# A change to a kernel

A Trainium2 kernel in Tile for eight cores. Each change is traced through the code before it is run; then its result is given, and at the end why.

## The inputs

From the reference program:

~~~python
D_MODEL = 1024
BATCH = 1
SEQ = 1024
DEPTH = 2
CHUNK = 64
Q_BLOCK = 128
HEAD_DIM = 64
ROPE_THETA = 10000.0
EPS = 1e-6
N_HEADS_TOTAL = D_MODEL // HEAD_DIM
SB_HEADS = N_HEADS_TOTAL // 4
SB_WIDTH = SB_HEADS * HEAD_DIM
SW_HEADS = N_HEADS_TOTAL // 2
SW_KV_HEADS = SW_HEADS // 4
SW_WINDOW = 128
SW_WINDOW_CHUNKS = SW_WINDOW // CHUNK
SW_WIDTH = SW_HEADS * HEAD_DIM
ML_HEADS = N_HEADS_TOTAL // 4
ML_NOPE = HEAD_DIM
ML_ROPE = HEAD_DIM // 2
ML_V = HEAD_DIM
ML_Q_RANK = D_MODEL // 4
ML_KV_RANK = D_MODEL // 8
ML_WIDTH = ML_HEADS * ML_V
MIX_WIDTH = SB_WIDTH + SW_WIDTH + ML_WIDTH
D_FF = 4 * D_MODEL
IN_SB = 3 * SB_WIDTH
IN_SW = SW_WIDTH + 2 * SW_KV_HEADS * HEAD_DIM
IN_ML = ML_Q_RANK + ML_KV_RANK + ML_ROPE
IN_WIDTH = IN_SB + IN_SW + IN_ML
kernel_name = "hybrid_stickbreak_swa_mla_block"
_drawn_inputs = setup_float32
def setup_float32(seed: int = 0) -> dict:
    key = jax.random.key(0)
    ks = jax.random.split(key, 16)
    def nrm(k, shape, scale):
        return jax.random.normal(k, shape, jnp.float32) * scale
    def gain(k, shape):
        return 1.0 + 0.02 * jax.random.normal(k, shape, jnp.float32)
    return {
        "x": nrm(ks[0], (BATCH, SEQ, D_MODEL), 1.0),
        "attn_norm": gain(ks[1], (DEPTH, D_MODEL)),
        "w_in": nrm(ks[2], (DEPTH, D_MODEL, IN_WIDTH), D_MODEL ** -0.5),
        "mla_q_norm": gain(ks[3], (DEPTH, ML_Q_RANK)),
        "mla_kv_norm": gain(ks[4], (DEPTH, ML_KV_RANK)),
        "w_mla_uq": nrm(ks[5], (DEPTH, ML_Q_RANK, ML_HEADS * (ML_NOPE + ML_ROPE)), ML_Q_RANK ** -0.5),
        "w_mla_ukv": nrm(ks[6], (DEPTH, ML_KV_RANK, ML_HEADS * (ML_NOPE + ML_V)), ML_KV_RANK ** -0.5),
        "sink_logits": nrm(ks[7], (DEPTH, SW_HEADS), 0.5),
        "group_norm": gain(ks[8], (DEPTH, MIX_WIDTH)),
        "w_out": nrm(ks[9], (DEPTH, MIX_WIDTH, D_MODEL), MIX_WIDTH ** -0.5),
        "mlp_norm": gain(ks[10], (DEPTH, D_MODEL)),
        "w_mlp_in": nrm(ks[11], (DEPTH, D_MODEL, D_FF), D_MODEL ** -0.5),
        "w_mlp_out": nrm(ks[12], (DEPTH, D_FF, D_MODEL), D_FF ** -0.5),
        "final_norm": gain(ks[13], (D_MODEL,)),
    }
def setup_float32(seed=0):
    import zlib
    import numpy as np
    out = dict(_drawn_inputs(seed))
    spreads = {}
    factors = {'mla_q_norm': 8.0,
     'mla_kv_norm': 4.655,
     'sink_logits': 8.0,
     'group_norm': 3.171,
     'mlp_norm': 3.036,
     'final_norm': 2.711}
    for name, (base, spread) in spreads.items():
        noise = np.random.default_rng([zlib.crc32(name.encode()), seed]).standard_normal(out[name].shape)
        drawn = base * np.exp(spread * noise) if base else spread * noise
        out[name] = __import__('jax').numpy.asarray(drawn.astype(out[name].dtype))
    for name, factor in factors.items():
        out[name] = (out[name] * factor).astype(out[name].dtype)
    return out
def setup_inputs():
    return {k: jnp.asarray(v).astype(jnp.bfloat16) for k, v in setup_float32(0).items()}
~~~

## The kernel

This version passes the check below. Parts that the changes do not touch are left out, as marked.

~~~python
import numpy as np
import ml_dtypes
import concourse.bass as bass
from concourse import mybir
BF = mybir.dt.bfloat16
F32 = mybir.dt.float32
HF = mybir.dt.float16
AF = mybir.ActivationFunctionType
OP = mybir.AluOpType
AX = mybir.AxisListType
EPS = 1e-6
ALL = ("core_a", "core_b", "hbm")
GROUPS = [list(range(8))]
NEG = -30000.0
L = 2
# ... lines 16 to 22 left out
def _const_tables():
    i = np.arange(128)
    ident = np.eye(128)
# ... lines 26 to 38 left out
    common = np.concatenate([ident, negtri, perm128, permml], axis=1)
    half = []
    for h in range(2):
        k = np.arange(128)[:, None]
        q = np.arange(64)[None, :]
        sb = np.where(k < 64 * h + q, 0.0, NEG)
# ... lines 45 to 47 left out
        ml = np.where(kc <= lim, 0.0, NEG)
        half.append(np.concatenate([sb, ml], axis=1))
# ... lines 50 to 58 left out
    cml = np.concatenate([np.ones((64, 1024)), c, c, np.zeros((32, 1024))])
    sml = np.concatenate([np.zeros((64, 1024)), s, s, np.zeros((32, 1024))])
    rope = np.stack([csw, ssw, cml, sml], axis=1)
    rope = rope.reshape(128, 4, 8, 128).transpose(2, 0, 1, 3).reshape(8 * 128, 512)
    return common, half, rope
def kernel(tc, ins, outs):
# ... lines 65 to 74 left out
        def __getattr__(self, name):
            fn = getattr(self.eng, name)
            def call(*a, **k):
                i = fn(*a, **k)
                if pinned[0]:
                    tc.keep_in_program_order(i)
                return i
            return call
    V, S, T, G = Ordered(nc.vector), Ordered(nc.scalar), Ordered(nc.tensor), nc.gpsimd
    with tc.sbuf_pool(name="const", bufs=1) as cp, tc.sbuf_pool(name="wts", bufs=1) as wp, \
            tc.sbuf_pool(name="act", bufs=1) as ap, tc.sbuf_pool(name="tmp", bufs=1) as tp, tc.sbuf_pool(name="tmp2", bufs=2) as tp2, \
            tc.psum_pool(name="ps", bufs=1) as pp:
        def warm(n, to):
            for _ in range(n):
# ... lines 89 to 103 stand in the diff
        gst = cp.tile([64, 128], BF, name="gst")
        nc.vector.memset(gst[:], 0.0)
        sink1 = cp.tile([1, 2], BF, name="sink1")
        with tc.issue_after(exp_set[0].ins):
            gsa = cp.tile([16, 128], BF, name="gsa")
            nc.scalar.dma_start(out=gsa[:], in_=ins["attn_norm"].rearrange("l (k p) -> (l k) p", p=128))
            for r0, nm, pat in ((48, "mla_q_norm", "l (k p) -> (l k) p"), (52, "mla_kv_norm", "l (k p) -> (l k) p"),
                                (16, "mlp_norm", "l (k p) -> (l k) p"), (32, "group_norm", "l (k p) -> (l k) p"), (56, "final_norm", "(k p) -> k p")):
# ... lines 112 to 117 stand in the diff
        rope = cp.tile([128, 4, 128], HF, name="rope")
        pid = nc.gpsimd.partition_id()
        hsel = pid % 2
# ... lines 121 to 126 stand in the diff
            tc.add_manual_dep(a.ins, b.ins.name, NS, reason="order")
        def act_exp(*a, **k):
            i = S.activation(*a, **k)
            after(i, exp_set[0])
            return i
        SY = mybir.DependencyInfo(mybir.DependencyClass.Sync, mybir.DependencyReason.DATA)
        def load(out, in_, src=None):
            d = nc.sync.dma_start(out=out, in_=in_)
            if src is not None:
                tc.add_manual_dep(d.ins, src.ins.name, SY, reason="prefetch order")
        def alloc_in():
            l = len(Wml)
            Wml.append(wp.tile([128, 8, 416], BF, tag="wml", name=f"wml{l}"))
            Wsb.append(wp.tile([128, 8, 768], BF, tag="wsb", name=f"wsb{l}"))
            Wsw.append(wp.tile([128, 8, 768], BF, tag="wsw", name=f"wsw{l}"))
            Wuq.append(wp.tile([128, 2, 384], BF, tag="wuq", name=f"wuq{l}"))
            Wukv.append(wp.tile([128, 512], BF, tag="wukv", name=f"wukv{l}"))
        def chunks_in(l):
            wv = ins["w_in"][l].rearrange("(k p) n -> p k n", p=128)
            out = []
            for k0 in (0, 4):
                out.append([(Wml[l][:, k0:k0 + 4, :], wv[:, k0:k0 + 4, 1536:1952])])
            out.append([(Wuq[l][:], ins["w_mla_uq"][l].rearrange("(k p) n -> p k n", p=128)), (Wukv[l][:], ins["w_mla_ukv"][l])])
            for t, lo in ((Wsb[l], 0), (Wsw[l], 768)):
                for k0 in (0, 4):
                    out.append([(t[:, k0:k0 + 4, :], wv[:, k0:k0 + 4, lo:lo + 768])])
            return out
        def chunks_out(l):
            Wo.append(wp.tile([128, 8, 1024], BF, tag="wo", name=f"wo{l}"))
            W1.append(wp.tile([128, 8, 512], BF, tag="w1", name=f"w1{l}"))
            W2.append(wp.tile([128, 4, 1024], BF, tag="w2", name=f"w2{l}"))
            out = []
            for t, nm, kc, ks in ((Wo, "w_out", 8, 2), (W1, "w_mlp_in", 8, 4), (W2, "w_mlp_out", 4, 2)):
                wv = ins[nm][l].rearrange("(k p) n -> p k n", p=128)
                for k0 in range(0, kc, ks):
                    out.append([(t[l][:, k0:k0 + ks, :], wv[:, k0:k0 + ks, :])])
            return out
        pending = []
        def feed(src=None):
            if pending:
                for o, i in pending.pop(0):
                    load(o, i, src)
# ... lines 169 to 172 left out
        while pending:
            feed()
        PIECES = [(0, 32), (32, 32), (64, 32), (96, 32)]
        NP = len(PIECES)
        gains = cp.tile([128, 64], F32, name="gains")
        gO = cp.tile([64, L, 16], F32, name="gO")
        def load_gains0():
            gps = bank(0, (128, 16), F32, "gpsa")
            T.matmul(gps[:], gsa[:], ident[0:16, 0:16], start=True, stop=True)
            V.tensor_copy(gains[:, 0:16], gps[:])
        def load_gains():
            gps = bank(0, (128, 64), F32, "gps")
            T.matmul(gps[:], gst[:], ident[0:64, 0:64], start=True, stop=True)
# ... lines 186 to 188 left out
        sinkb = cp.tile([128, 2], F32, name="sinkb")
        sink8 = cp.tile([128, 2], F32, name="sink8")
        def load_sinks():
            sps = bank(5, (128, 2), F32, "sps")
            T.matmul(sps[:], ones[0:1, :], sink1[:], start=True, stop=True)
            V.tensor_copy(sinkb[:], sps[:])
            V.tensor_scalar(sink8[:], sps[:], 8.0, None, OP.mult)
        def fold_w1(l):
            for k in range(8):
                tc.keep_in_program_order(nc.vector.tensor_scalar(W1[l][:, k, :], W1[l][:, k, :], gains[:, 16 + 8 * l + k:17 + 8 * l + k], None, OP.mult))
        def rsqrt_eps(out, ms):
            n = int(np.prod(out.shape[1:]))
            lg = tp.tile([128, 256], F32, tag="lg", name="lg")
# ... lines 202 to 204 left out
            act_exp(view, ms, AF.Ln, bias=epst[:])
            act_exp(out, view, AF.Exp, scale=-0.5)
        def a2a(pairs, stream, pattern="R p S f -> S p R f", rep=None):
            with tc.collective(replica_groups=GROUPS, shared_outs=[o for o, _ in pairs], sems=1, stream=stream) as cc:
                (recv,) = cc.sems
                inc = 0
                for o, i in pairs:
                    if rep:
                        inc += cc.remote_dma_broadcast_einops(o, i, remote_sem=recv, repeat=rep)
                    else:
                        inc += cc.remote_dma_broadcast_einops(o, i, remote_sem=recv, rearrange=pattern)
                cc.wait_inc(recv, inc, acquire=[o for o, _ in pairs])
        def scaled(src, col, n, name):
            t = tp2.tile([128, 8, n], F32, tag="xgn", name=name)
            V.tensor_tensor(t[:], src, gains[:, col:col + 8].unsqueeze(2).to_broadcast([128, 8, n]), OP.mult)
            return t
        def joint_rstd(ps, b, name):
            c, n = PIECES[ps[0]][0], sum(PIECES[p][1] for p in ps)
            sq = tp2.tile([128, 8, n], BF, tag=f"sqp{n}", name="sqp_" + name)
            for p in ps:
                o = PIECES[p][0] - c
                S.activation(sq[:, :, o:o + PIECES[p][1]], X[p][:], AF.Square)
            ps_ = bank(b, (128, 128), F32, "ms_" + name)
            for k in range(8):
                T.matmul(ps_[:, 0:n], o1024, sq[:, k, :], start=(k == 0), stop=(k == 7))
            rs = tp2.tile([128, 2, n], F32, tag=f"rs{n}", name="rs_" + name)
            act_exp(rs[:, 0, :], ps_[:, 0:n], AF.Ln, bias=epst[:])
            act_exp(rs[:, 1, :], rs[:, 0, :], AF.Exp, scale=-0.5)
            return rs[:, 1, :]
        def norm_sq(p, col):
            n = PIECES[p][1]
            sq = tp2.tile([128, 8, n], BF, tag="sqp32", name="sqp")
            S.activation(sq[:], X[p][:], AF.Square)
            xs = scaled(X[p][:], col, n, "xs")
            ms = bank(5, (128, 256), F32, "msn")
            for k in range(8):
                T.matmul(ms[:, 0:n], o1024, sq[:, k, :], start=(k == 0), stop=(k == 7))
            return xs, ms, n
        def norm_out(st, dst):
            xs, ms, n = st
# ... lines 245 to 248 left out
        class Proj:
            def __init__(self, l):
                self.l = l
                self.h, self.st = [], {}
                self.s_ml = ap.tile([96, 8, 128], HF, tag="s_ml", name="s_ml")
                self.s_mlq = ap.tile([96, 8, 64], HF, tag="s_mlq", name="s_mlq")
                self.s_vml = ap.tile([128, 8, 64], HF, tag="s_vml", name="s_vml")
                self.s_sb = ap.tile([64, 8, 192], HF, tag="s_sb", name="s_sb")
                self.s_vsb = ap.tile([128, 8, 64], HF, tag="s_vsb", name="s_vsb")
                self.s_sw = ap.tile([64, 8, 256], HF, tag="s_sw", name="s_sw")
                self.s_vsw = ap.tile([128, 8, 64], HF, tag="s_vsw", name="s_vsw")
# ... lines 260 to 275 left out
            def norm_sq(self, p):
                st = norm_sq(p, 8 * self.l)
                self.st[p] = st
            def norm_out(self, p):
                c, n, hT = self.h[p // 2]
                o, pn = PIECES[p][0] - c, PIECES[p][1]
                norm_out(self.st[p], hT[:, :, o:o + pn])
# ... lines 283 to 293 left out
            def qk_sb(self, i=-1):
                l = self.l
                c, n, hT = self.h[i]
                if self.sbk is None:
                    self.sbk = bank(3, (128, 2, 128), F32, "sbk")
                for m in range(4):
                    for k in range(8):
                        T.matmul((self.sbp, self.sbk)[m // 2][:, m % 2, c:c + n], Wsb[l][:, k, 128 * m:128 * m + 128], hT[:, k, :], start=(k == 0), stop=(k == 7))
            def sv(self, i=-1):
                l = self.l
                if self.sbv is None:
                    self.sbv = bank(2, (128, 256), F32, "sbv")
# ... lines 306 to 308 left out
            def sw(self, i=-1):
                l = self.l
                if self.swq is None:
                    self.swq = bank(0, (128, 4, 128), F32, "swq")
                    self.swkv = bank(1, (128, 2, 128), F32, "swkv")
# ... lines 314 to 321 left out
            def latents(self):
                l, lat = self.l, self.lat
                sql = tp.tile([128, 3, 128], BF, tag="sql", name="sql")
                S.activation(sql[:], lat[:, 0:3, :], AF.Square)
                self.kra = kra = tp.tile([96, 2, 128], HF, tag="kra", name="kra")
                V.tensor_tensor(kra[64:96, 0, :], lat[64:96, 3, :], rope[64:96, 2, :], OP.mult)
                V.tensor_tensor(kra[64:96, 1, :], lat[64:96, 3, :], rope[64:96, 3, :], OP.mult)
                lms = bank(5, (128, 2, 128), F32, "lms")
                T.matmul(lms[:, 0, :], o256, sql[:, 0, :], start=True, stop=False)
                T.matmul(lms[:, 0, :], o256, sql[:, 1, :], start=False, stop=True)
                T.matmul(lms[:, 1, :], o128, sql[:, 2, :], start=True, stop=True)
                self.lms = lms
            def lat_norm(self):
                self.lr = tp.tile([128, 2, 128], F32, tag="lr", name="lr")
                rsqrt_eps(self.lr[:], self.lms[:])
            def lat_out(self):
                l, lat = self.l, self.lat
                self.cT = cT = tp.tile([128, 3, 128], HF, tag="cT", name="cT")
                for m, gc, li in ((0, 48 + 2 * l, 0), (1, 49 + 2 * l, 0), (2, 52 + l, 1)):
                    V.scalar_tensor_tensor(cT[:, m, :], lat[:, m, :], gains[:, gc:gc + 1], self.lr[:, li, :], OP.mult, OP.mult)
            def evac_sb(self):
                sbp = self.sbp
                sview = self.s_sb[:].rearrange("p (t q h) f -> p t q h f", t=2, q=2)
                for par in range(2):
                    r0 = 64 * par
                    S.copy(sview[:, :, par, :, 128:192], sbp[r0:r0 + 64].rearrange("p t (h f) -> p t h f", h=2))
                    V.tensor_copy(sview[:, :, par, 0, 0:128], self.sbk[r0:r0 + 64])
                kview = self.s_sb[:].rearrange("p (j h) f -> p j h f", h=2)
                V.tensor_copy(kview[:, :, 1, 0:128], kview[:, :, 0, 0:128])
            def send_sb(self):
                vv = self.s_vsb[:].rearrange("p (j h) f -> p j h f", h=2)
                S.copy(vv[:, :, 0, :], self.sbv[:].rearrange("p (j f) -> p j f", f=64))
# ... lines 354 to 356 left out
                a2a([(r_sb[:], self.s_sb[:]), (r_vsb[:], self.s_vsb[:])], "sb")
                return r_sb, r_vsb
            def up(self):
                l, cT = self.l, self.cT
                qml = bank(7, (128, 4, 128), F32, "qml")
# ... lines 362 to 364 left out
                kml = bank(6, (128, 4, 128), F32, "kml")
                for j in range(4):
                    T.matmul(kml[0:64, j, :], Wukv[l][:, 128 * j:128 * j + 64], cT[:, 2, :], start=True, stop=True)
                kv5 = bank(5, (128, 384), F32, "kv5")
                vml, krp = kv5[:, 0:256], kv5[:, 256:384]
                T.matmul(vml.rearrange("p (j f) -> p j f", f=64), cT[:, 2, :], Wukv[l][:].rearrange("p (j f) -> p j f", f=128)[:, :, 64:128], start=True, stop=True)
                T.matmul(krp[64:96], ident[64:96, 64:96], self.kra[64:96, 0, :], start=True, stop=False)
                T.matmul(krp[64:96], permml[64:96, 64:96], self.kra[64:96, 1, :], start=False, stop=True)
                self.qml, self.kml, self.vml, self.krp = qml, kml, vml, krp
            def sw_rope(self):
                swq, swkv = self.swq, self.swkv
                self.wa = wa = tp.tile([128, 5, 128], HF, tag="wa", name="wa")
                self.wb = wb = tp.tile([128, 5, 128], HF, tag="wb", name="wb")
                for dst, ti in ((wa, 0), (wb, 1)):
                    V.tensor_tensor(dst[:, 4, :], swkv[:, 0, :], rope[:, ti, :], OP.mult)
                for dst, ti in ((wa, 0), (wb, 1)):
                    V.tensor_tensor(dst[:, 0:4, :], swq[:], rope[:, ti:ti + 1, :].to_broadcast([128, 4, 128]), OP.mult)
            def sw_rot(self):
                wa, wb, s_sw, s_vsw = self.wa, self.wb, self.s_sw, self.s_vsw
                wview = s_sw[:].rearrange("p (t q) f -> p t q f", q=2)
                krot = bank(6, (128, 128), F32, "krot")
                T.matmul(krot[:], ident, wa[:, 4, :], start=True, stop=False)
                T.matmul(krot[:], perm128, wb[:, 4, :], start=False, stop=True)
                qrot = bank(5, (128, 4, 128), F32, "qrot")
                T.matmul(qrot[:], ident, wa[:, 0:4, :], start=True, stop=False)
                T.matmul(qrot[:], perm128, wb[:, 0:4, :], start=False, stop=True)
                for par in range(2):
                    S.copy(wview[:, :, par, 0:128], qrot[64 * par:64 * par + 64])
                gv = s_sw[:].rearrange("p (g i) f -> p g i f", g=2)
                for g in range(2):
                    V.tensor_copy(gv[:, g, 0, 128:256], krot[64 * g:64 * g + 64])
                V.tensor_copy(gv[:, :, 1:4, 128:256], gv[:, :, 0:1, 128:256].to_broadcast([64, 2, 3, 128]))
            def sw_v(self):
                gv = self.s_vsw[:].rearrange("p (g i) f -> p g i f", g=2)
                S.copy(gv[:, :, 0, :], self.swkv[:, 1, :].rearrange("p (g f) -> p g f", g=2))
# ... lines 400 to 408 stand in the diff
                self.qb = qb = tp.tile([96, 4, 128], HF, tag="qb", name="qb")
                V.tensor_tensor(qb[64:96], qml[64:96], rope[64:96, 3:4, :].to_broadcast([32, 4, 128]), OP.mult)
                V.tensor_tensor(qa[:], qml[0:96], rope[0:96, 2:3, :].to_broadcast([96, 4, 128]), OP.mult)
            def ml_k(self):
                s_ml = self.s_ml
                mview = s_ml[:].rearrange("p (j h) f -> p j h f", h=2)
                S.copy(s_ml[64:96, 0, 0:128], self.krp[64:96])
                S.copy(mview[0:64, :, 0, 0:128], self.kml[0:64])
                vv = self.s_vml[:].rearrange("p (j h) f -> p j h f", h=2)
                S.copy(vv[:, :, 0, :], self.vml.rearrange("p (j f) -> p j f", f=64))
            def ml_dup(self):
                s_ml = self.s_ml
                mview = s_ml[:].rearrange("p (j h) f -> p j h f", h=2)
                vv = self.s_vml[:].rearrange("p (j h) f -> p j h f", h=2)
                V.tensor_copy(vv[:, :, 1, :], vv[:, :, 0, :])
                V.tensor_copy(mview[0:64, :, 1, 0:128], mview[0:64, :, 0, 0:128])
                V.tensor_copy(s_ml[64:96, 1:8, :], s_ml[64:96, 0:1, :].to_broadcast([32, 7, 128]))
            def ml_rot(self):
                qrp = bank(7, (128, 4, 128), F32, "qrp")
                T.matmul(qrp[0:96], ident[0:96, 0:96], self.qa[:], start=True, stop=False)
                T.matmul(qrp[0:96], permml[64:96, 0:96], self.qb[64:96], start=False, stop=True)
                S.copy(self.s_mlq[:].rearrange("p (j h) f -> p j h f", h=2), qrp[0:96].rearrange("p j (h f) -> p j h f", h=2))
# ... lines 431 to 439 stand in the diff
                after(pre, i)
            return pre
        pinned[0] = True
        xps = bank(2, (128, 8, 128), BF, "xps")
        for k in range(8):
            T.transpose(xps[:, k, :], x_tok[:, 128 * k:128 * k + 128], identb[:])
        X = []
        for p, (c, n) in enumerate(PIECES):
            X.append(ap.tile([128, 8, n], F32, tag=f"x{p}", name=f"x{p}"))
            V.tensor_copy(X[p][:], xps[:, :, c:c + n])
        load_gains0()
        pr = Proj(0)
        warm(8, pr.lat[:, 0:2, :])
        pr.norm((0, 1))
        warm(3, pr.lat[:, 0:2, :])
        pr.norm((2, 3))
        pr.qk_lat(0)
        pr.qk_lat(1)
        load_gains()
        pr.latents()
        pr.qk_sb(0)
        pr.qk_sb(1)
        pr.sv(0)
        for l in range(L):
            if l > 0:
                pr.latents()
            pr.sv()
            pr.evac_sb()
            pr.lat_norm()
            r_sb, r_vsb = pr.send_sb()
            spt = table("softplus", [])
            after(spt, exp_set[0])
            pr.lat_out()
            if l == 0:
                load_sinks()
                pr.up()
                pr.ml_rope()
                pr.sw(0)
                pr.sw(1)
            else:
                pr.sw()
# ... lines 481 to 483 left out
            zb, zv = {}, {}
            def sb_scores(kbs):
                for kb in kbs:
                    b_, o_ = offs[kb]
                    if b_ not in zb:
                        zb[b_] = bank(b_, name=f"z{b_}")
                    zv[kb] = z = zb[b_][:, o_:o_ + 64 * (8 - kb)]
                    T.matmul(z.rearrange("p (r f) -> p r f", f=64), r_sb[:, kb, 0:128], r_sb[:, kb:8, 128:192], start=(kb < 5), stop=False, skip_group_check=True)
                    T.matmul(z[:, 0:64], ident, sbmask, start=False, stop=True, skip_group_check=True)
            spw = ap.tile([128, 2, 8, 512], HF, tag="ys", name="spw")
            sp, wt = spw[:, 0], spw[:, 1]
            def softplus(kbs):
                for kb in kbs:
                    n = 64 * (8 - kb)
                    i = S.activation(sp[:, kb, 512 - n:512], zv[kb], AF.Softplus, scale=0.125)
                    after(i, spt)
                    sps_i.append(i)
            sps_i = []
            sb_scores((4, 2, 6, 3, 5))
            pr.sw_rope()
            if l > 0:
                pr.up()
            softplus((6,))
            pr.sw_v()
# ... lines 508 to 532 stand in the diff
            def sw_scores(i):
                swb[i] = bank(6 + i, (128, 4, 128), F32, f"sw{i}")
                for r in range(4 * i, 4 * i + 4):
                    sc = swb[i][:, r % 4, :]
                    T.matmul(sc[64:128, :], r_sw[:, r, 64:128], r_sw[:, r, 128:256], start=True, stop=True, skip_group_check=True)
                    T.matmul(sc[0:64, 0:64], r_sw[:, r, 0:64], r_sw[:, r, 128:192], start=True, stop=True, skip_group_check=True)
# ... lines 539 to 620 stand in the diff
            rg = tp.tile([128, 3, 128], HF, tag="rg", name="rg")
            oN = ap.tile([128, 8, 128], HF, tag="oN", name="oN")
            rOg = ap.tile([64, 16, 128], HF, tag="rOg", name="rOg")
            wps = []
            GR = ((0, 4, o256), (4, 12, o512), (12, 16, o256))
# ... lines 626 to 632 stand in the diff
                V.tensor_tensor(sqo[:, mid:b, :], rO[:, mid:b, :], rO[:, mid:b, :], OP.mult)
                for j in range(a, b):
                    T.matmul(gms[:], mat[0:64, :], sqo[:, j, :], start=(j == a), stop=(j == b - 1))
            def go_rs(g):
                rsqrt_eps(rg[:, g, :], gmsb[g][:])
            def go_n(g):
                a, b, mat = GR[g]
                src = rOg[:, a:b, :].rearrange("p (k q) f -> p k q f", q=2)
                nk = (b - a) // 2
                for par in range(2):
                    V.tensor_tensor(oN[64 * par:64 * par + 64, a // 2:b // 2, :], src[:, :, par, :], rg[0:64, g:g + 1, :].to_broadcast([64, nk, 128]), OP.mult)
            def go_mm(g, hs=(0, 1)):
                a, b, mat = GR[g]
                if not wps:
                    wps.extend(bank(6 + i, (128, 8, 64), F32, f"wps{i}") for i in range(2))
                for h in hs:
                    for m in range(8):
# ... lines 650 to 656 stand in the diff
                o_sb = ap.tile([64, 8, 64], HF, tag="o_sb", name="o_sb")
# ... lines 658 to 718 stand in the diff
            go_mm(1)
            go_mm(0, (0,))
            go_sq(2)
            go_mm(0, (1,))
            go_rs(2)
            go_n(2)
            go_mm(2)
            x1, hx, xg = [], [], []
            hxa = ap.tile([128, 4, 8, 8, 32], BF, tag="ys", name="hxa")
            for p, (c, n) in enumerate(PIECES):
                xg.append(ap.tile([128, 8, n], BF, tag=f"xg{p}", name=f"xg{p}"))
                hx.append(hxa[:, p])
                V.tensor_tensor(xg[p][:], wps[p // 2][:, :, c % 64:c % 64 + n], X[p][:], OP.add)
                a2a([(hx[p], xg[p][:])], f"ag{p}", rep="R p k f -> S p R k f")
            for p, (c, n) in enumerate(PIECES):
                x1.append(ap.tile([128, 8, n], F32, tag=f"x1{p}", name=f"x1{p}"))
                pinned[0] = True
                V.tensor_tensor(x1[p][:], wps[p // 2][:, :, c % 64:c % 64 + n], X[p][:], OP.add)
# ... lines 737 to 739 left out
            yra = ap.tile([128, 4, 8, 256], BF, tag="yra", name="yra")
            ysa = ap.tile([128, 2, 8, 8, 32], BF, tag="hm", name="ysa")
            r2 = ap.tile([128, 128], F32, tag="r2", name="r2")
            last = l + 1 == L
            if last:
                oall = wp.tile([128, 8, 1024], BF, tag="wo", name="oall")
            def mlp_norm():
                sq = tp.tile([128, 8, 128], BF, tag="sq", name="sq_mlp")
                for p, (c, n) in enumerate(PIECES):
                    S.activation(sq[:, :, c:c + n], x1[p][:], AF.Square)
                ms2 = bank(5, (128, 256), F32, "ms2")[:, 0:128]
                def fill():
                    for k in range(8):
                        T.matmul(ms2, o1024, sq[:, k, :], start=(k == 0), stop=(k == 7))
                    lg2 = tp.tile([128, 256], F32, tag="lg", name="lg2")
                    act_exp(lg2[:, 0:128], ms2, AF.Ln, bias=epst[:])
                    act_exp(r2[:], lg2[:, 0:128], AF.Exp, scale=-1.0)
                return fill
            hms = {}
            def mlp_in(p, m):
                c, n = PIECES[p]
                nt = 8 * n
                if m == 0:
                    hms[p] = ap.tile([128, 4, nt], BF, tag=f"hm{p % 2}", name="hm")
                hp = bank(m % 2, name="hp")
                for k in range(8):
                    T.matmul(hp[:, 0:nt].rearrange("p (r f) -> p r f", f=n), W1[l][:, k, 128 * m:128 * m + 128], hx[p][:, :, k, :], start=(k == 0), stop=(k == 7))
                rl = tp2.tile([128, nt], BF, tag="rl", name="rl")
                S.activation(rl[:, 0:nt], hp[:, 0:nt], AF.Relu)
                h_i = V.tensor_tensor(hms[p][:, m, :], rl[:, 0:nt], rl[:, 0:nt], OP.mult)
                if m % 2 == 0:
                    feed(h_i)
            def mlp_out(p, m2):
# ... lines 773 to 775 left out
                yp = bank(2 + m2 % 2, name="yp")
# ... lines 777 to 784 left out
                else:
                    S.copy(dst, src)
                if m2 == 3:
                    a2a([(yra[:, p], ys.rearrange("p r m f -> p r (m f)"))], f"rs{p}")
            def reduce_piece(p):
                c, n = PIECES[p]
                red = bank(4, name="red")
                for r in range(8):
                    T.matmul(red[:, 0:8 * n], identb[:], yra[:, p, r, :], start=(r == 0), stop=(r == 7))
                dl = tp2.tile([128, 8, n], F32, tag="dl", name="dl")
                V.tensor_tensor(dl[:], red[:, 0:8 * n].rearrange("p (m f) -> p m f", f=n), r2[:, c:c + n].unsqueeze(1).to_broadcast([128, 8, n]), OP.mult)
                X[p] = ap.tile([128, 8, n], F32, tag=f"x{p}", name=f"x{p}")
                V.tensor_tensor(X[p][:], dl[:], x1[p][:], OP.add)
# ... lines 798 to 800 left out
            def final_out(p):
                oT = ap.tile([128, 8, PIECES[p][1]], BF, tag=f"oT{p % 2}", name="oT")
                norm_out(fin[p], oT[:])
                fin[p] = oT
            def final_tr(p):
                c, n = PIECES[p]
                oT = fin[p]
                ofin = ap.tile([128, 1024], BF, tag=f"ofin{p % 2}", name="ofin")
                for i in range(2):
                    ops = bank(6 + i, (128, 4, 128), BF, "ops")
                    for k in range(4):
                        T.transpose(ops[0:n, k, :], oT[:, 4 * i + k, :], identb[:])
                    (S.copy, V.tensor_copy)[i](ofin[c:c + n, 512 * i:512 * i + 512], ops[0:n].rearrange("p k f -> p (k f)"))
                a2a([(oall[c:c + n], ofin[c:c + n, :])], f"ag{p}", rep="R p f -> S p R f")
# ... lines 815 to 818 left out
            def at(p, step, f, *a):
                todo.setdefault((p, step), []).append(do(f, *a))
            def run(p, step):
# ... lines 822 to 824 left out
            if not last:
# ... lines 826 to 852 left out
            else:
                pr = npr
# ... lines 855 to 861 left out
~~~

## The check

Each version is built for the chip and then run in the instruction-level simulator with its race detector on. The run must end, and the outputs must be finite and agree with the reference within bounds. A version can fail by a data race, a semaphore race, a deadlock, NaN or inf, wrong values, a read of memory that it has not written, or a refusal by the build. The simulator fills memory that was never written with NaN and refuses most reads of bytes that still belong to an earlier tile. Tile gives a tile its slot at its first write; tiles of one tag take their slots in the order in which the code first writes them, while other ready work may be reordered; a deadlock over slots is found when the kernel is built. The race detector takes semaphore waits and drains, with what follows from them, as order. Queue order serves between TensorE's matmuls and transposes, except in the row-tile case below; on another engine it does not order a compute instruction's write after an earlier compute instruction's read, whatever the distance. It also counts as data races, when nothing orders them, two engines on one PSUM bank and 32-partition quadrant, reads included; two matmuls from different row tiles of one tiling mode into one bank and quadrant; and two Pool instructions in which different Q7 cores both read or both write the same 16 partitions, the cores being counted from each operand's start partition. A wait on an engine's compute instruction covers its earlier compute instructions. Most reads of SBUF or PSUM bytes last written under another tensor's name are refused, padding included.

## Change 1, to the kernel above

~~~diff
--- before.py
+++ after.py
@@ -89,15 +89,15 @@
                 T.matmul(to, ident, common[:, 0:2, :], start=True, stop=True, skip_group_check=True)
         def bank(b, shape=(128, 512), dt=F32, name="bank"):
             return pp.tile(list(shape), dt, tag=f"b{b}", name=name)
-        x_tok = ap.tile([128, 1024], BF, name="x_tok")
+        x_tok = ap.tile([128, 1024], BF, tag="o_sw", name="x_tok")
         nc.sync.dma_start(out=x_tok[:], in_=ins["x"][0])
         common = cp.tile([128, 4, 128], HF, name="common")
         nc.sync.dma_start(out=common[:], in_=common_d[:, :].rearrange("p (a b) -> p a b", b=128))
         ident, negtri, perm128, permml = (common[:, j, :] for j in range(4))
-        flat = cp.tile([128, 6, 128], HF, name="flat")
-        for j, v in enumerate((-8.0, 1.0, 1 / 128, 1 / 256, 1 / 512, 1 / 1024)):
+        flat = cp.tile([128, 7, 128], HF, name="flat")
+        for j, v in enumerate((-8.0, 1.0, 1 / 128, 1 / 256, 1 / 512, 1 / 1024, -NEG / 8)):
             nc.vector.memset(flat[:, j, :], v)
-        negones, ones, o128, o256, o512, o1024 = (flat[:, j, :] for j in range(6))
+        negones, ones, o128, o256, o512, o1024, big = (flat[:, j, :] for j in range(7))
         exp_set = [S.preload_act_table_set("natural_log_exp_and_others")]
         identb = cp.tile([128, 128], BF, name="identb")
         nc.vector.tensor_copy(identb[:], ident)
@@ -112,6 +112,10 @@
                 src = ins[nm].rearrange(pat, p=128)
                 nc.scalar.dma_start(out=gst[r0:r0 + src.shape[0], :], in_=src)
             nc.scalar.dma_start(out=sink1[:], in_=ins["sink_logits"].rearrange("l o -> o l"))
+        r_vsw = cp.tile([128, 8, 128], HF, name="r_vsw")
+        vwin = cp.tile([128, 8, 128], HF, name="vwin")
+        r_vml = cp.tile([128, 8, 128], HF, name="r_vml")
+        onesb = cp.tile([128, 128], BF, name="onesb")
         epst = cp.tile([128, 1], F32, name="epst")
         nc.vector.memset(epst[:], EPS)
         half = cp.tile([128, 320], HF, name="half")
@@ -121,6 +125,10 @@
         nc.gpsimd.dma_start(out=rope[:], in_=rope_d[bass.ds(pid * 128, 128), :].rearrange("p (a b) -> p a b", b=128))
         nc.gpsimd.dma_start(out=half[:], in_=half_d[bass.ds(hsel * 128, 128), :])
         sbmask, mlmask = half[:, 0:64], half[:, 64:320]
+        nc.gpsimd.memset(onesb[:], 1.0)
+        for t in (r_vsw, vwin, r_vml):
+            nc.gpsimd.memset(t[:, :, 64:128], 1.0)
+        nc.gpsimd.memset(vwin[64:128, 0, :], 0.0)
         Wml, Wsb, Wsw, Wuq, Wukv, Wo, W1, W2 = [], [], [], [], [], [], [], []
         NS = mybir.DependencyInfo(mybir.DependencyClass.NoSync, mybir.DependencyReason.DATA)
         def after(a, b):
@@ -400,9 +408,8 @@
                 V.tensor_copy(gv[:, :, 1:4, :], gv[:, :, 0:1, :].to_broadcast([128, 2, 3, 64]))
             def send_sw(self):
                 r_sw = ap.tile([64, 8, 256], HF, tag="r_sw", name="r_sw")
-                r_vsw = ap.tile([128, 8, 64], HF, tag="r_vsw", name="r_vsw")
-                a2a([(r_sw[:], self.s_sw[:]), (r_vsw[:], self.s_vsw[:])], "sw")
-                return r_sw, r_vsw
+                a2a([(r_sw[:], self.s_sw[:]), (r_vsw[:, :, 0:64], self.s_vsw[:])], "sw")
+                return r_sw
             def ml_rope(self):
                 qml = self.qml
                 self.qa = qa = tp.tile([96, 4, 128], HF, tag="qa", name="qa")
@@ -431,9 +438,8 @@
             def send_ml(self):
                 r_ml = ap.tile([96, 8, 128], HF, tag="r_ml", name="r_ml")
                 r_mlq = ap.tile([96, 8, 64], HF, tag="r_mlq", name="r_mlq")
-                r_vml = ap.tile([128, 8, 64], HF, tag="r_vml", name="r_vml")
-                a2a([(r_ml[:], self.s_ml[:]), (r_mlq[:], self.s_mlq[:]), (r_vml[:], self.s_vml[:])], "ml")
-                return r_ml, r_mlq, r_vml
+                a2a([(r_ml[:], self.s_ml[:]), (r_mlq[:], self.s_mlq[:]), (r_vml[:, :, 0:64], self.s_vml[:])], "ml")
+                return r_ml, r_mlq
         def table(name, behind):
             pre = S.preload_act_table_set(name)
             for i in behind:
@@ -508,25 +514,27 @@
             pr.ml_k()
             softplus((4, 5))
             pr.sw_rot()
-            r_sw, r_vsw = pr.send_sw()
+            r_sw = pr.send_sw()
             if l > 0:
                 pr.ml_rope()
             pr.ml_rot()
             pr.ml_dup()
-            r_ml, r_mlq, r_vml = pr.send_ml()
+            r_ml, r_mlq = pr.send_ml()
             sb_scores((1, 7, 0))
             softplus((7, 3, 2, 1, 0))
             exp_set[0] = table("natural_log_exp_and_others", sps_i)
             for i_ in (3, 4, 6, 7):
                 feed(sps_i[i_])
-            vwin = tp.tile([128, 8, 64], HF, tag="vwin", name="vwin")
-            G.memset(vwin[64:128, 0, :], 0.0)
-            G.tensor_copy(vwin[0:64, :, :], r_vsw[0:64, :, :])
-            G.tensor_copy(vwin[64:128, 1:8, :], r_vsw[64:128, 0:7, :])
+            suffix = ap.tile([128, 8, 512], HF, tag="yra", name="suffix")
+            for kb in range(1, 8):
+                G.memset(suffix[:, kb, 64 * kb:64 * kb + 64], 0.0)
+            for kb in range(6, -1, -1):
+                n = 64 * (7 - kb)
+                V.tensor_tensor(suffix[:, kb, 512 - n:512], sp[:, kb + 1, 512 - n:512], suffix[:, kb + 1, 512 - n:512], OP.add)
+            G.tensor_copy(vwin[0:64, :, 0:64], r_vsw[0:64, :, 0:64])
+            G.tensor_copy(vwin[64:128, 1:8, 0:64], r_vsw[64:128, 0:7, 0:64])
             smx = [tp.tile([128, 2, 4], F32, tag=f"smx{i}", name="smx") for i in range(2)]
-            ssum = [tp.tile([128, 3, 4], F32, tag=f"ssum{i}", name="ssum") for i in range(2)]
-            sub = [tp.tile([128, 4, 128], F32, tag=("sq", "pe3")[i], name="sub") for i in range(2)]
-            pwn = [tp.tile([128, 4, 128], HF, tag=f"pwn{i}", name="pwn") for i in range(2)]
+            swd = [tp.tile([128, 2, 4, 128], BF, tag=f"swd{i}", name="swd") for i in range(2)]
             ptw = [tp.tile([128, 4, 128], HF, tag=f"ptw{i}", name="ptw") for i in range(2)]
             o_sw = ap.tile([64, 8, 128], HF, tag="o_sw", name="o_sw")
             swb = [None, None]
@@ -539,82 +547,76 @@
                     if r > 0:
                         T.matmul(sc[0:64, 64:128], r_sw[:, r, 0:64], r_sw[:, r - 1, 192:256], start=True, stop=True, skip_group_check=True)
                     else:
-                        V.memset(sc[0:64, 64:128], NEG)
+                        T.matmul(sc[0:64, 64:128], negones[0:1, 0:64], big[0:1, 0:64], start=True, stop=True, skip_group_check=True)
             def sw_max(i):
                 V.reduce_max(smx[i][:, 0], swb[i][:], axis=AX.X)
                 V.tensor_scalar(smx[i][:, 0], smx[i][:, 0], sink8[:, l:l + 1], None, OP.max)
-                V.tensor_tensor(sub[i][:], swb[i][:], smx[i][:, 0].unsqueeze(2).to_broadcast([128, 4, 128]), OP.subtract)
+                for r in range(4):
+                    V.tensor_scalar(swd[i][:, 0, r, :], ident, smx[i][:, 0, r:r + 1], -1.0, OP.mult, OP.mult)
+            def sw_sink(i):
+                act_exp(smx[i][:, 1], smx[i][:, 0], AF.Exp, bias=sinkb[:, l:l + 1], scale=-0.125)
+                for r in range(4):
+                    G.tensor_scalar(swd[i][:, 1, r, :], ident, smx[i][:, 1, r:r + 1], None, OP.mult)
             def sw_exp(i):
-                act_exp(pwn[i][:], sub[i][:], AF.Exp, scale=0.125)
-                act_exp(ssum[i][:, 1], smx[i][:, 0], AF.Exp, bias=sinkb[:, l:l + 1], scale=-0.125)
-                V.reduce_sum(ssum[i][:, 0], pwn[i][:], axis=AX.X)
-            def sw_norm(i):
-                V.tensor_tensor(ssum[i][:, 0], ssum[i][:, 0], ssum[i][:, 1], OP.add)
-                V.reciprocal(ssum[i][:, 2], ssum[i][:, 0])
-                for r in range(4):
-                    V.tensor_scalar(pwn[i][:, r, :], pwn[i][:, r, :], ssum[i][:, 2, r:r + 1], None, OP.mult)
-            def sw_tr(i):
-                twb = bank(6 + i, (128, 4, 128), HF, "twb")
-                for r in range(4):
-                    T.transpose(twb[:, r, :], pwn[i][:, r, :], ident)
-                V.tensor_copy(ptw[i][:], twb[:])
+                st = bank(6 + i, (128, 4, 128), F32, f"swt{i}")
+                T.matmul(st[:], onesb[:], swd[i][:, 0], start=True, stop=False, skip_group_check=True)
+                for r in range(4 * i, 4 * i + 4):
+                    sc = st[:, r % 4, :]
+                    T.matmul(sc[0:64, :], r_sw[:, r, 128:192], r_sw[:, r, 0:128], start=False, stop=True, skip_group_check=True)
+                    T.matmul(sc[64:128, 64:128], r_sw[:, r, 192:256], r_sw[:, r, 64:128], start=False, stop=True, skip_group_check=True)
+                    if r > 0:
+                        T.matmul(sc[64:128, 0:64], r_sw[:, r - 1, 192:256], r_sw[:, r, 0:64], start=False, stop=True, skip_group_check=True)
+                    else:
+                        T.matmul(sc[64:128, 0:64], negones[0:1, 0:64], big[0:1, 0:64], start=False, stop=True, skip_group_check=True)
+                return act_exp(ptw[i][:], st[:], AF.Exp, scale=0.125)
             def sw_pv(i):
                 osw = bank(6 + i, (128, 4, 128), F32, f"osw{i}")
                 for r in range(4 * i, 4 * i + 4):
-                    oc = osw[0:64, r % 4, :]
-                    T.matmul(oc[:, 64:128], r_vsw[:, r, :], ptw[i][:, r % 4, 64:128], start=True, stop=True, skip_group_check=True)
-                    T.matmul(oc[:, 0:64], vwin[:, r, :], ptw[i][:, r % 4, 0:64], start=True, stop=True, skip_group_check=True)
-                S.copy(o_sw[:, 4 * i:4 * i + 4, :], osw[0:64])
+                    oc = osw[:, r % 4, :]
+                    T.matmul(oc[:, 64:128], r_vsw[:, r, :], ptw[i][:, r % 4, 64:128], start=(r % 4 == 0), stop=False, skip_group_check=True)
+                    T.matmul(oc[:, 0:64], vwin[:, r, :], ptw[i][:, r % 4, 0:64], start=False, stop=False, skip_group_check=True)
+                T.matmul(osw[64:128], onesb[:, 0:64], swd[i][:, 1], start=False, stop=True, skip_group_check=True)
+                sums = tp2.tile([64, 4, 128], F32, tag="xgn", name="sums")
+                V.reciprocal(sums[:], osw[64:128])
+                V.tensor_tensor(o_sw[:, 4 * i:4 * i + 4, :], osw[0:64], sums[:], OP.mult)
             pt = ap.tile([128, 8, 512], HF, tag="hm", name="pt")
             msc = 96.0 ** -0.5
-            SBANK = ((5,), (3,), (2, 1), (6, 7))
-            stt = {}
-            def ml_scores(i):
-                ncol = 256 * (i + 1)
-                halves = [(c, min(512, ncol - c)) for c in range(0, ncol, 512)]
-                sbk = [bank(b, (128, min(ncol, 512)), name=f"s{i}") for b in SBANK[i]]
-                for hi, (c, n) in enumerate(halves):
-                    last = c + n == ncol
-                    T.matmul(sbk[hi][:, 0:n].rearrange("p (b f) -> p b f", f=128), r_mlq[:, 2 * i:2 * i + 2, :].rearrange("p r f -> p (r f)"), r_ml[:, c // 128:(c + n) // 128, 0:128], start=True, stop=not last, skip_group_check=True)
-                    if last:
-                        T.matmul(sbk[hi][:, n - 256:n], ident, mlmask, start=False, stop=True, skip_group_check=True)
-                stt[i] = [ncol, halves, sbk]
-            def ml_max(i):
-                ncol, halves, sbk = stt[i]
-                mx = tp2.tile([128, 4], F32, tag=f"mx{i}", name="mx")
-                for hi, (c, n) in enumerate(halves):
-                    V.reduce_max(mx[:, hi:hi + 1], sbk[hi][:, 0:n], axis=AX.X)
-                if len(halves) == 2:
-                    V.tensor_scalar(mx[:, 2:3], mx[:, 0:1], mx[:, 1:2], -msc, OP.max, OP.mult)
-                else:
-                    V.tensor_scalar(mx[:, 2:3], mx[:, 0:1], -msc, None, OP.mult)
-                stt[i].append(mx)
-            def ml_exp(i):
-                ncol, halves, sbk, mx = stt[i]
-                pe = tp.tile([128, ncol], HF, tag=f"pe{i}", name="pe")
-                sm = tp2.tile([128, 4], F32, tag=f"sm{i}", name="sm")
-                for hi, (c, n) in enumerate(halves):
-                    e = act_exp(pe[:, c:c + n], sbk[hi][:, 0:n], AF.Exp, bias=mx[:, 2:3], scale=msc, accum_out=sm[:, hi:hi + 1])
-                stt[i] += [pe, sm]
-                return e
-            def ml_norm(i):
-                ncol, halves, sbk, mx, pe, sm = stt[i]
-                if len(halves) == 2:
-                    V.tensor_tensor(sm[:, 0:1], sm[:, 0:1], sm[:, 1:2], OP.add)
-                V.reciprocal(sm[:, 2:3], sm[:, 0:1])
-                V.tensor_scalar(pe[:, 0:ncol], pe[:, 0:ncol], sm[:, 2:3], None, OP.mult)
-            def ml_tr(i):
-                ncol, halves, sbk, mx, pe, sm = stt[i]
-                nb = ncol // 128
-                tb = bank(SBANK[i][0], (128, nb, 128), HF, "tb")
-                for kb in range(nb):
-                    T.transpose(tb[:, kb, :], pe[:, 128 * kb:128 * kb + 128], ident)
-                V.tensor_copy(pt[:, 0:nb, 128 * i:128 * i + 128], tb[:, 0:nb, :])
+            mld = tp.tile([128, 4, 128], BF, tag="mld", name="mld")
+            mmx = tp.tile([128, 4, 4], F32, tag="mmx", name="mmx")
+            MP = ((3, 0, 512, 5), (3, 512, 512, 4), (2, 0, 512, 5), (2, 512, 256, 4), (1, 0, 512, 5), (0, 0, 256, 4))
+            def ml_max(j):
+                i, c, n, b = MP[j]
+                last = c + n == 256 * (i + 1)
+                sc = bank(b, (128, 512), F32, f"s{i}{c}")
+                T.matmul(sc[:, 0:n].rearrange("p (b f) -> p b f", f=128), r_mlq[:, 2 * i:2 * i + 2, :].rearrange("p r f -> p (r f)"), r_ml[:, c // 128:(c + n) // 128, 0:128], start=True, stop=not last, skip_group_check=True)
+                if last:
+                    T.matmul(sc[:, n - 256:n], ident, mlmask, start=False, stop=True, skip_group_check=True)
+                V.reduce_max(mmx[:, i, c // 512:c // 512 + 1], sc[:, 0:n], axis=AX.X)
+                if last:
+                    if c:
+                        V.tensor_tensor(mmx[:, i, 0:1], mmx[:, i, 0:1], mmx[:, i, 1:2], OP.max)
+                    V.tensor_scalar(mld[:, i, :], ident, mmx[:, i, 0:1], -1.0, OP.mult, OP.mult)
+            def ml_exp(kbs, b):
+                i = kbs[0] // 2
+                w = 128 * (4 - i)
+                st = bank(b, (128, len(kbs), w), F32, f"mt{kbs[0]}")
+                for a, kb in enumerate(kbs):
+                    sc = st[:, a, :]
+                    T.matmul(sc, onesb[:], mld[:, i:4, :], start=(a == 0), stop=False, skip_group_check=True)
+                    T.matmul(sc, r_ml[:, kb, 0:128], r_mlq[:, 2 * i:8, :], start=False, stop=False, skip_group_check=True)
+                    T.matmul(sc[:, 0:128], mlmask[:, 128 * (kb % 2):128 * (kb % 2) + 128], ident, start=False, stop=True, skip_group_check=True)
+                return act_exp(pt[:, kbs[0]:kbs[0] + len(kbs), 512 - w:512], st[:], AF.Exp, scale=msc)
+            oml = []
+            def ml_pv(kbs):
+                if not oml:
+                    oml.append(bank(5, name="oml"))
+                for kb in kbs:
+                    c = 128 * (kb // 2)
+                    T.matmul(oml[0][:, c:512], r_vml[:, kb, :], pt[:, kb, c:512], start=(kb == 7), stop=(kb == 0), skip_group_check=True)
             def sb_weights(kb):
                 n = 64 * (8 - kb)
-                for kk in range(7, kb, -1):
-                    nn = 64 * (8 - kk)
-                    T.matmul(zv[kb][:, n - nn:n], negones, sp[:, kk, 512 - nn:512], start=False, stop=False, skip_group_check=True)
+                if kb < 7:
+                    T.matmul(zv[kb][:, 64:n], negones, suffix[:, kb, 512 - n + 64:512], start=False, stop=False, skip_group_check=True)
                 T.matmul(zv[kb], negtri, sp[:, kb, 512 - n:512], start=False, stop=True, skip_group_check=True)
                 return act_exp(wt[:, kb, 512 - n:512], zv[kb], AF.Exp, scale=0.125)
             sqo = ap.tile([64, 16, 128], BF, tag="s_sw", name="sqo")
@@ -626,7 +628,7 @@
             gmsb = {}
             def go_sq(g):
                 a, b, mat = GR[g]
-                gms = gmsb[g] = bank(5, (128, 256), F32, "gms")[:, 0:128]
+                gms = gmsb[g] = bank((0, 1, 2)[g], (128, 256), F32, "gms")[:, 0:128]
                 G.tensor_tensor(rOg[:, a:b, :], rO[:, a:b, :], gO[:, l, a:b].unsqueeze(2).to_broadcast([64, b - a, 128]), OP.mult)
                 mid = (a + b) // 2
                 S.activation(sqo[:, a:mid, :], rO[:, a:mid, :], AF.Square)
@@ -650,7 +652,7 @@
                         for k in range(a // 2, b // 2):
                             T.matmul(wps[h][:, m, :], Wo[l][:, k, 128 * m:128 * m + 128], oN[:, k, 64 * h:64 * h + 64], start=(k == 2 and m == 0), stop=(k == 7), skip_group_check=True)
             def sb_out():
-                osb = bank(4, name="osb")
+                osb = bank(0, name="osb")
                 for kb in range(8):
                     n = 64 * (8 - kb)
                     T.matmul(osb[0:64, 512 - n:512], r_vsb[:, kb, :], wt[:, kb, 512 - n:512], start=(kb == 0), stop=(kb == 7), skip_group_check=True)
@@ -658,61 +660,51 @@
                 S.copy(o_sb[:], osb[0:64, :].rearrange("p (r f) -> p r f", f=64))
                 a2a([(rO[:, 0:4, :].rearrange("p j (h f) -> p (j h) f", h=2), o_sb[:])], "osb")
             def ml_out():
-                oml = bank(1, name="oml")
-                for kb in range(8):
-                    c = 128 * (kb // 2)
-                    T.matmul(oml[0:64, c:512], r_vml[:, kb, :], pt[:, kb, c:512], start=(kb == 0), stop=(kb == 7), skip_group_check=True)
                 o_ml = ap.tile([64, 8, 64], HF, tag="o_ml", name="o_ml")
-                S.copy(o_ml[:], oml[0:64, :].rearrange("p (r f) -> p r f", f=64))
+                sums = tp2.tile([64, 4, 128], F32, tag="xgn", name="sums")
+                flat_s = sums[:].rearrange("p a b -> p (a b)")
+                for c in (256, 0):
+                    V.reciprocal(flat_s[:, c:c + 256], oml[0][64:128, c:c + 256])
+                    V.tensor_tensor(o_ml[:].rearrange("p r f -> p (r f)")[:, c:c + 256], oml[0][0:64, c:c + 256], flat_s[:, c:c + 256], OP.mult)
                 a2a([(rO[:, 12:16, :].rearrange("p j (h f) -> p (j h) f", h=2), o_ml[:])], "oml")
             sw_scores(0)
             sw_max(0)
             sw_scores(1)
             sw_max(1)
+            ml_max(0)
             for kb in (7, 6, 5):
                 sb_weights(kb)
+            feed(sb_weights(4))
             sw_exp(0)
-            e = sb_weights(4)
-            feed(e)
-            ml_scores(0)
+            sw_sink(0)
+            ml_max(1)
             sw_exp(1)
-            sw_norm(0)
+            sw_sink(1)
             sb_weights(3)
-            sw_norm(1)
-            ml_max(0)
-            e = sb_weights(2)
-            feed(e)
-            sw_tr(0)
-            sb_weights(1)
-            sw_tr(1)
+            ml_max(2)
             sw_pv(0)
-            sb_weights(0)
+            feed(sb_weights(2))
+            ml_max(3)
             sw_pv(1)
             a2a([(rO[:, 4:12, :], o_sw[:])], "osw")
-            ml_scores(1)
-            ml_max(1)
-            ml_exp(0)
+            sb_weights(1)
+            ml_max(4)
+            ml_exp((6, 7), 3)
+            sb_weights(0)
+            ml_max(5)
+            feed(ml_exp((4, 5), 2))
             sb_out()
-            ml_scores(2)
-            ml_max(2)
-            ml_exp(1)
-            ml_scores(3)
-            ml_norm(0)
-            ml_max(3)
-            feed(ml_exp(2))
-            ml_norm(1)
-            ml_tr(0)
-            ml_tr(1)
-            feed(ml_exp(3))
-            ml_norm(2)
+            ml_exp((3,), 1)
+            feed(ml_exp((2,), 3))
+            ml_pv((7, 6, 5, 4))
+            ml_exp((1,), 2)
+            ml_exp((0,), 4)
+            ml_pv((3, 2, 1, 0))
+            ml_out()
             go_sq(1)
-            ml_tr(2)
             go_rs(1)
-            ml_norm(3)
-            ml_tr(3)
             go_sq(0)
             go_rs(0)
-            ml_out()
             go_n(1)
             go_n(0)
             fold_w1(l)
~~~

### Trace

1. Hunks in order.
- `x_tok` moves to tag `o_sw` (2048 B a partition, as `o_sw` has). `flat` gains row 6, `big` = 3750.
- `r_vsw`, `vwin`, `r_vml` become persistent [128,8,128] HF tiles in `cp`; `onesb` is new. Pool memsets fill the ones columns and zero `vwin[64:128, 0, :]`.
- `send_sw` and `send_ml` receive into columns 0:64.
- `suffix` (tag `yra`) gets Pool memsets and VectorE adds; `swd` replaces `ssum`, `sub`, `pwn`.
- Sliding-window scores are recomputed transposed on banks 6 and 7. MLA takes maxima on banks 4 and 5, then transposed scores on banks 3, 2, 1, 3, 2, 4.
- `gms` goes to banks 0, 1, 2, `osb` to bank 0, `oml` to bank 5. The schedule is rewritten.

2. Does `x_tok` collide with `o_sw`? Its last readers are the eight `T.transpose` calls before layer 0. `o_sw` is first written by `sw_pv(0)`, and its 64 partitions are written whole before the send. No collision.

3. Is the mask value right? `negones[0:1,0:64]` against `big[0:1,0:64]` gives one product, -8 × 3750 = -30000. 3750 is exact in fp16, and both operands start at partition 0, row tile 0. This replaces a VectorE memset of the same block.

4. Is `suffix` fully written? The memsets cover `suffix[kb, 64kb:64kb+64]` for kb 1 to 7.
- kb=6: n=64, `suffix[6,448:512]` = `sp[7,448:512]` + the zeros of `suffix[7,448:512]`.
- kb=3: n=256, columns 256:512 read `suffix[4,256:512]`, whose first 64 are zeros and the rest came from the kb=4 trip.
- kb=0: columns 64:512.
- `sb_weights(kb)` reads from 512-n+64 = 64kb+64, exactly what was added. Column block j holds the sum of `sp[kk]` for kk from kb+1 to j, as the removed loop built.
- The slot is 16384 B for `yra`, and `suffix` needs 8192.

5. Are the transposed window scores right?
- `onesb` times the diagonal `swd[i][:,0]` puts -max[q] in every row and sets every written bit of the bank; later matmuls with `start=False` add.
- Rows 0:64 take keys 128:192 for all queries. Rows 64:128 take keys 192:256 for queries 64:128, and block r-1 for queries 0:64; r=0 adds -30000. That is the layout `ptw` had after the old transposes.
- In `sw_pv`, r%4==0 starts with M=128 and clears the bank's bits; the other column blocks overwrite. Rows 64:128 collect key sums through the ones columns, then the sink through `swd[i][:,1]`.
- The maximum is rounded to bf16 in the scores but not in the sink term. For a maximum near 64 that is at most about 0.125 × 0.125, some 1.6% of the sink weight. This is small and finite.

6. MLA.
- `ml_exp((4,5),2)`: i=2, w=256, 2×256×4 = 2048 B, one bank. `mld[:,2:4]` comes from `ml_max(0)` to `ml_max(3)`, all earlier.
- `(6,7)` needs `mld[:,3]`, from j=1. `(3,)` needs j=4, and `(0,)` needs j=5.
- The mask matmul yields `mlmask[q,k]` in columns 0:128, the diagonal query block.
- `ml_pv` starts at kb=7 on columns 384:512, clearing the bank; kb=0 ends over 0:512. `pt` is written from 128·(kb//2), exactly where it is read.
- The bf16 maximum cancels between numerator and sum.

7. Can the banks deadlock? `offs` is left out. `ml_max(1)` on bank 4 follows `sb_weights(4)`, bank 3 is reused after kb 3 and 5, bank 2 after kb 2 and 6, and bank 0 after kb 0. Nothing printed contradicts such a map. `oml` takes bank 5 after `ml_max(4)` has been reduced. `feed` is still called eight times a layer.

8. Operands and space. Each `V.tensor_tensor` takes one PSUM input beside `sums`. Pool operands are all SBUF. Additions come to about 13.6 KiB and removals (`pe0` to `pe3`, `pwn`, `x_tok`, the old receive tiles, the old `vwin`, small statistics) to about 12.5 KiB. Growth is small, and the total cannot be formed from the printed lines.

9. Pool neighbours: which cores do the new Pool instructions use? The Pool compute instructions printed in the earlier version had 64 partitions: `vwin[0:64]`, `vwin[64:128]`, `rOg`. Counted from the start partition, those starting at 64 put cores 0 to 3 on partitions 64 to 127. The change adds instructions over all 128, in which cores 4 to 7 serve partitions 64 to 127.
- Set-up: `memset(t[:, :, 64:128], 1.0)` for `r_vml` has core 4 writing partitions 64-79. Then `memset(vwin[64:128, 0, :], 0.0)` has core 0 writing partitions 64-79. A wait for the overlapping `vwin` memset would cover that one and the earlier ones, but `r_vml`'s memset comes after it and shares no bytes with `vwin`.
- Each layer: `G.memset(suffix[:, kb, ...])` has cores 4 to 7 writing 64 to 127. Then `G.tensor_copy(vwin[64:128, 1:8, 0:64], ...)` has cores 0 to 3 writing the same partitions.

10. Does a wait order the second pair? The copy needs the `"sw"` collective's receive, which follows from projection work and not from the `suffix` memsets. Only the VectorE adds wait for those memsets, and the copy takes nothing from these adds. The Trainium skill's GPSIMD page says consecutive Pool instructions are no barrier between Q7 cores, so queue position does not close it.

11. Next neighbour: `G.tensor_scalar(swd[i][:,1,r,:], ident, ...)` covers 128 partitions. Cores 4 to 7 read `ident` and write `swd` on 64 to 127, after cores 0 to 3 read `r_vsw[64:128]` and wrote `vwin` there. Its inputs come from ScalarE's `sw_sink`, through VectorE maxima of `r_sw` scores. None of that waits for the `vwin` copy, whose consumer `sw_pv` comes later. This pair is open too.

12. Persistent receive tiles: could layer 1's remote write overtake layer 0's reads? `shared_outs` names `r_vsw[:, :, 0:64]`, so local reads of those bytes precede readiness. The ones columns lie outside the received bytes.

13. Weighing. Arithmetic, coverage and bank order hold on the printed lines. The open fault is Pool instructions with different Q7 cores writing (and reading) the same partitions with no wait between them, first at the set-up memsets and again in each layer. The check's wording counts that as a data race even without shared bytes. What remains in doubt is whether the builder adds an unseen order between them. The forecast is a data race.

Verdict before the run: it fails with a data race (chance of passing: 36 in 100).

### Result

The version passed the check.

## Why change 1 passed

A near version was refused by the build:

~~~text
AssertionError: tensor_tensor: in0 and in1 cannot both be in PSUM; an instruction reads at most one non-scalar input from PSUM (copy one to SBUF first)
~~~

From that version to this one (the hunks that bear on the fault; 5 others are left out):

~~~diff
--- before.py
+++ after.py
@@ -576,5 +577,7 @@
                     T.matmul(oc[:, 0:64], vwin[:, r, :], ptw[i][:, r % 4, 0:64], start=False, stop=False, skip_group_check=True)
                 T.matmul(osw[64:128], onesb[:, 0:64], swd[i][:, 1], start=False, stop=True, skip_group_check=True)
-                V.tensor_tensor(o_sw[:, 4 * i:4 * i + 4, :], osw[0:64], osw[64:128], OP.divide)
+                sums = tp2.tile([64, 4, 128], F32, tag="xgn", name="sums")
+                V.reciprocal(sums[:], osw[64:128])
+                V.tensor_tensor(o_sw[:, 4 * i:4 * i + 4, :], osw[0:64], sums[:], OP.mult)
             pt = ap.tile([128, 8, 512], HF, tag="hm", name="pt")
             msc = 96.0 ** -0.5
@@ -659,5 +662,9 @@
             def ml_out():
                 o_ml = ap.tile([64, 8, 64], HF, tag="o_ml", name="o_ml")
-                V.tensor_tensor(o_ml[:], oml[0][0:64, :].rearrange("p (r f) -> p r f", f=64), oml[0][64:128, :].rearrange("p (r f) -> p r f", f=64), OP.divide)
+                sums = tp2.tile([64, 4, 128], F32, tag="xgn", name="sums")
+                flat_s = sums[:].rearrange("p a b -> p (a b)")
+                for c in (256, 0):
+                    V.reciprocal(flat_s[:, c:c + 256], oml[0][64:128, c:c + 256])
+                    V.tensor_tensor(o_ml[:].rearrange("p r f -> p (r f)")[:, c:c + 256], oml[0][0:64, c:c + 256], flat_s[:, c:c + 256], OP.mult)
                 a2a([(rO[:, 12:16, :].rearrange("p j (h f) -> p (j h) f", h=2), o_ml[:])], "oml")
             sw_scores(0)
~~~

The riskiest place is the new normalisation. Each output bank now carries the values in partitions 0 to 63 and the sums in 64 to 127, so VectorE must combine two halves of one PSUM bank.

The near version did that in one instruction, `osw[0:64], osw[64:128], OP.divide`, and `ml_out` divided `oml[0]` the same way. The build's message says in0 and in1 cannot both be in PSUM. It names no line; likely `sw_pv` met it first, being traced earlier, but `ml_out` breaks the same rule. The Trainium skill's PSUM page gives the chip's side: VectorE reads a second PSUM tensor input as zeros, with no error.

This version first runs `V.reciprocal(sums[:], osw[64:128])`, with one PSUM input and an SBUF output. It then multiplies `osw[0:64]` by `sums`, one PSUM input and one SBUF input. `ml_out` does the same through `flat_s`, for columns 256 to 511 and then 0 to 255, so all 512 are covered. `sums` lies on partitions 0 to 63, as `osw[0:64]` and `o_sw` do, and is written before it is read.

That the Pool instructions raised no race is a result of the run. The printed code names no wait between them; likely Tile, which generates the semaphores here, supplied the order.

The trace in hindsight. Steps 9 to 11 went wrong, and step 13 rested on them. The core map is right: `G.memset(suffix[:, kb, 64 * kb:64 * kb + 64], 0.0)` puts cores 4 to 7 on partitions 64 to 127, and `G.tensor_copy(vwin[64:128, 1:8, 0:64], ...)` puts cores 0 to 3 there. That hazard is real on trn2.

What was assumed is that only a shared byte makes Tile place a wait. Step 9 (for the set-up memsets) and steps 10 and 11 searched for shared bytes or data dependencies, found none that ordered the pairs and called them open. Yet the printed Pool calls carry no hand-written semaphore at all, so every wait is Tile's; missing shared bytes do not show a missing wait. The pass shows the detector met no unordered pair; which wait ordered them is not shown.

Step 8 did close the operand rule that stopped the near version, though in one clause. In step 7, "eight times a layer" counts only the attention part; `mlp_in` also calls `feed(h_i)`.

To carry over. When a change makes VectorE combine two parts of a matmul's output, check that each instruction takes at most one tensor input from PSUM. Before calling two Pool instructions under Tile a race, do not infer from the absence of shared bytes that Tile placed no wait between them.
